# A change to a kernel

A Trainium2 kernel in Tile for eight cores. Each change is traced through the code before it is run; then its result is given, and at the end why.

## The inputs

From the reference program:

~~~python
D_MODEL = 1024
BATCH = 1
SEQ = 1024
DEPTH = 1
GRID_W = 64
CTX_LEN = 256
D_MIX = D_MODEL
D_CONV = D_MIX // 2
CONV_HEADS = 8
CONV_HEAD_DIM = D_CONV // CONV_HEADS
D_CONV_H = (CONV_HEADS // 2) * CONV_HEAD_DIM
D_SSM = D_MIX - D_CONV
SSM_GROUP = 16
SSM_GROUPS = D_SSM // SSM_GROUP
SSM_STATE = 64
D_IN = 3 * D_CONV + D_SSM
D_FF = 2816
N_MOD = 9
EPS = 1e-6
DT_MIN = 1e-3
DT_MAX = 1e-1
kernel_name = "hymba_style_conv_s5_macaron_dit_block"
_drawn_inputs = setup_float32
def setup_float32(seed: int = 0) -> dict:
    key = jax.random.key(0)
    ks = iter(jax.random.split(key, 40))
    f32 = jnp.float32
    def nrm(shape, scale):
        return scale * jax.random.normal(next(ks), shape, f32)
    def gain(shape):
        return 1.0 + nrm(shape, 0.05)
    L = DEPTH
    G, P, H = SSM_GROUPS, SSM_STATE, SSM_GROUP
    return {
        'x': nrm((BATCH, SEQ, D_MODEL), 1.0),
        'c': nrm((BATCH, D_MODEL), 1.0),
        'ctx': nrm((BATCH, CTX_LEN, D_MODEL), 1.0),
        'c_ctx': nrm((D_MODEL,), 1.0),
        'w_ada': nrm((L, D_MODEL, N_MOD * D_MODEL), 0.5 * D_MODEL ** -0.5),
        'b_ada': nrm((L, N_MOD * D_MODEL), 0.02),
        'ffn1_g_pre': gain((L, D_MODEL)),
        'ffn1_g_post': gain((L, D_MODEL)),
        'ffn1_w_gu': nrm((L, D_MODEL, 2 * D_FF), D_MODEL ** -0.5),
        'ffn1_w_down': nrm((L, D_FF, D_MODEL), D_FF ** -0.5),
        'mix_g_pre': gain((L, D_MODEL)),
        'mix_g_post': gain((L, D_MODEL)),
        'w_in': nrm((L, D_MODEL, D_IN), D_MODEL ** -0.5),
        'conv_w': nrm((L, 3, D_CONV), 3 ** -0.5),
        'ssm_lam_re': -0.5 + nrm((L, 2, G, P), 0.01),
        'ssm_lam_im': math.pi * jnp.arange(P, dtype=f32) + nrm((L, 2, G, P), 0.01),
        'ssm_log_dt': jax.random.uniform(next(ks), (L, 2, G), f32, math.log(DT_MIN), math.log(DT_MAX)),
        'ssm_b_re': nrm((L, 2, G, P, H), H ** -0.5),
        'ssm_b_im': nrm((L, 2, G, P, H), H ** -0.5),
        'ssm_c_re': nrm((L, 2, G, H, P), 0.5),
        'ssm_c_im': nrm((L, 2, G, H, P), 0.5),
        'ssm_d': nrm((L, D_SSM), 0.5),
        'w_glu': nrm((L, D_SSM, D_SSM), D_SSM ** -0.5),
        'b_glu': nrm((L, D_SSM), 0.02),
        'w_out': nrm((L, D_MIX, D_MODEL), D_MIX ** -0.5),
        'ffn2_g_pre': gain((L, D_MODEL)),
        'ffn2_g_post': gain((L, D_MODEL)),
        'ffn2_w_gu': nrm((L, D_MODEL, 2 * D_FF), D_MODEL ** -0.5),
        'ffn2_w_down': nrm((L, D_FF, D_MODEL), D_FF ** -0.5),
    }
def setup_float32(seed=0):
    import zlib
    import numpy as np
    out = dict(_drawn_inputs(seed))
    spreads = {}
    factors = {'ctx': 173.64,
     'c_ctx': 41.032,
     'ffn1_g_pre': 4.784,
     'ffn1_g_post': 6.721,
     'mix_g_post': 3.53,
     'ssm_lam_re': 200.0,
     'b_glu': 55.137,
     'ffn2_g_pre': 5.712,
     'ffn2_g_post': 7.574,
     'w_glu': 2.683,
     'ssm_lam_im': 3.648,
     'ssm_log_dt': 4.189,
     'ssm_b_re': 4.015,
     'ssm_b_im': 3.853,
     'ssm_c_re': 4.018,
     'ssm_c_im': 4.025}
    for name, (base, spread) in spreads.items():
        noise = np.random.default_rng([zlib.crc32(name.encode()), seed]).standard_normal(out[name].shape)
        drawn = base * np.exp(spread * noise) if base else spread * noise
        out[name] = jnp.asarray(drawn.astype(out[name].dtype))
    for name, factor in factors.items():
        out[name] = (out[name] * factor).astype(out[name].dtype)
    return out
def setup_inputs():
    return {k: jnp.asarray(v).astype(jnp.bfloat16) for k, v in setup_float32(0).items()}
~~~

## The kernel

This version passes the check below. Parts that the changes do not touch are left out, as marked.

~~~python
import math
import concourse.bass as bass
from concourse import mybir
from concourse.replica_groups import get_hbm_peer
BF = mybir.dt.bfloat16
F32 = mybir.dt.float32
I32 = mybir.dt.int32
AF = mybir.ActivationFunctionType
ALU = mybir.AluOpType
POOL = mybir.EngineType.Pool
P = 128
GROUPS = [list(range(8))]
EPS = 1e-6
# ... lines 14 to 16 left out
NX, NC = 128, 32
NT = NX + NC
# ... lines 19 to 36 left out
class Kernel:
    def __init__(self, tc, ins, outs, pool, psum):
        self.tc, self.nc, self.ins, self.out = tc, tc.nc, ins, outs[0]
        self.pool, self.psum = pool, psum
        self.flip = 0
    def sb(self, shape, dtype, name, tag=None, bufs=1):
        if tag is None:
            return self.pool.tile(shape, dtype, name=name)
        return self.pool.tile(shape, dtype, name=name, tag=tag, bufs=bufs)
    def ps(self, shape, dtype, tag):
        return self.psum.tile(shape, dtype, name="ps_" + tag, tag=tag)
    def exchange(self, out, src, kind, pattern):
        with self.tc.collective(replica_groups=GROUPS, shared_outs=[out], sems=1) as cc:
            inc = cc.remote_dma_broadcast_einops(out, src, remote_sem=cc.sems[0], **{kind: pattern})
            cc.wait_inc(cc.sems[0], inc, acquire=[out])
    def to_peer(self, pairs, stream):
        tc = self.tc
        with tc.collective(replica_groups=GROUPS, shared_outs=[o for o, _ in pairs], sems=len(pairs), stream=stream) as cc:
            for arm in tc.SwitchCoreId([POOL], n=128):
                peer = get_hbm_peer(arm.pa)
                for (o, src), sem in zip(pairs, cc.sems):
                    cc.remote_dma(o, src, remote_sem=sem, pid=peer.peer_pid, routing_id=peer.peer_routing_id, dma_engine_mask=peer.peer_dma_mask)
            for (o, _), sem in zip(pairs, cc.sems):
                cc.wait_inc(sem, 16, acquire=[o])
    def rsqrt(self, v, shape, name, out=None):
        nc = self.nc
        y = self.sb(shape, F32, name + "_y")[:]
        t = self.sb(shape, F32, name + "_t")[:]
        nc.vector.tensor_scalar(out=y.bitcast(I32), in0=v.bitcast(I32), scalar1=1, scalar2=None, op0=ALU.arith_shift_right)
        nc.vector.tensor_scalar(out=y.bitcast(I32), in0=y.bitcast(I32), scalar1=-1.0, scalar2=float(0x5F3759DF), op0=ALU.mult, op1=ALU.add)
        for _ in range(2):
            nc.vector.scalar_tensor_tensor(out=t, in0=y, scalar=-0.5, in1=y, op0=ALU.mult, op1=ALU.mult)
            nc.vector.tensor_tensor(out=t, in0=t, in1=v, op=ALU.mult)
            nc.vector.scalar_tensor_tensor(out=y, in0=t, scalar=1.5, in1=y, op0=ALU.add, op1=ALU.mult)
        return y
    def evac(self, out, in_):
        self.flip ^= 1
        if self.flip:
            self.nc.scalar.copy(out=out, in_=in_)
        else:
            self.nc.vector.tensor_copy(out=out, in_=in_)
    def rms_scale(self, out, sums):
        t = self.sb([P, NT], F32, "rms", "rms", 2)[:, 0 : out.shape[-1]]
        self.nc.scalar.activation(out=t, in_=sums, func=AF.Sqrt, scale=1.0 / 1024.0, bias=self.eps[:])
        with self.nc.allow_low_precision(reason="the scale multiplies bf16 activations"):
            self.nc.vector.reciprocal(out=out, in_=t)
# ... lines 83 to 96 stand in the diff
    def load_down(self, name, after=None):
        src = self.ins[name][0].rearrange("(f p) c -> p f c", p=P)
        tiles = []
        for i, (a, b) in enumerate(((0, 6), (6, 11))):
            w = self.sb([P, b - a, 1024], BF, name + str(i), "wd%d" % i)
            if i == 0:
                self.hold(w[0:1, 0, 0:1], after)
# ... lines 104 to 115 stand in the diff
            pg = self.ps([P, m], F32, "g")
            for k in range(8):
                nc.tensor.matmul(pg[:], lhsT=w[:, k, 0, cs], rhs=rhs(k, j), start=k == 0, stop=k == 7)
            pu = self.ps([P, m], F32, "u")
            for k in range(8):
                nc.tensor.matmul(pu[:], lhsT=w[:, k, 1, cs], rhs=rhs(k, j), start=k == 0, stop=k == 7)
# ... lines 122 to 127 stand in the diff
        py = self.ps([P, 2, cols.stop - cols.start], F32, "y")
        for i in range(2):
            d = 2 * j + i
            for f in range(11):
                w = wd[0][:, f] if f < 6 else wd[1][:, f - 6]
                self.nc.tensor.matmul(py[:, i, :], lhsT=w[:, d * 128 : (d + 1) * 128], rhs=act[:, f, cols], start=f == 0, stop=f == 10)
        return py
    def down(self, act, cols, wd, half):
        py = self.ps([P, 512], F32, "y")
        for f in range(11):
            w = wd[0][:, f] if f < 6 else wd[1][:, f - 6]
            self.nc.tensor.matmul(py[:], lhsT=act[:, f, cols], rhs=w[:, half * 512 : half * 512 + 512], start=f == 0, stop=f == 10)
        return py
    def add_normed(self, y, gp, x, name, next_norm):
        nc, sb = self.nc, self.sb
        V = nc.vector
        ss = sb([P, 4], F32, name + "_ss")
# ... lines 145 to 148 left out
        for i in range(2):
            sqj = sb([P, 512], BF, name + "_sq", "A", 4)
            nc.scalar.activation(out=sqj[:], in_=ys[1 - i], func=AF.Square, accum_out=ss[:, 1 - i : 2 - i])
            V.tensor_tensor(out=z[:, i], in0=ys[i], in1=gp[:, 512 * i : 512 * i + 512], op=ALU.mult)
        V.tensor_tensor(out=ss[:, 0:1], in0=ss[:, 0:1], in1=ss[:, 1:2], op=ALU.add)
        self.rms_scale(r[:, 0:1], ss[:, 0:1])
        for i in range(2):
            V.scalar_tensor_tensor(out=o[:, i], in0=z[:, i], scalar=r[:, 0:1], in1=x[:, 512 * i : 512 * i + 512], op0=ALU.mult, op1=ALU.add)
            if next_norm:
                sqj = sb([P, 512], BF, name + "_sq", "A", 4)
                nc.scalar.activation(out=sqj[:], in_=o[:, i], func=AF.Square, accum_out=ss[:, 2 + i : 3 + i])
        if not next_norm:
            return o
        V.tensor_tensor(out=ss[:, 2:3], in0=ss[:, 2:3], in1=ss[:, 3:4], op=ALU.add)
        self.rms_scale(r[:, 1:2], ss[:, 2:3])
        return o, r[:, 1:2]
    def spread(self, col, name, tag):
        bc = self.sb([P, 8, P], BF, name, tag)
        self.nc.gpsimd.tensor_copy(out=bc[:], in_=col.unsqueeze(2).to_broadcast([P, 8, P]))
        return bc
    def row_of(self, bc, ident, name):
        nc = self.nc
        o = self.sb([P, 1024], BF, name)
        for half in range(2):
            ps = self.ps([P, 4, P], F32, "u")
            for k in range(4):
                nc.tensor.matmul(ps[:, k, :], lhsT=bc[:, 4 * half + k, :], rhs=ident, start=True, stop=True)
            nc.scalar.copy(out=o[:, 512 * half : 512 * half + 512], in_=ps[:].rearrange("p k d -> p (k d)"))
        return o
    def keep_warm(self, rhs, n):
        p = self.ps([P, 512], F32, "g")
        for i in range(n):
            self.nc.tensor.matmul(p[:], lhsT=self.ones[:], rhs=rhs, start=True, stop=True)
    def build(self):
        tc, nc, ins, sb = self.tc, self.nc, self.ins, self.sb
        V = nc.vector
        pid = nc.sync.partition_id()
        hf = pid & 1
        gpid = nc.gpsimd.partition_id()
# ... lines 188 to 194 stand in the diff
        self.eps = sb([P, 1], F32, "eps")
        V.memset(self.eps[:], EPS)
        warm = sb([P, 1], F32, "warm")
        nc.scalar.activation(out=warm[:], in_=self.ones[:, 0:1], func=AF.Silu)
        vec = sb([P, P], BF, "vec")
        dtr = sb([4, 2], BF, "dtr")
        wada = sb([P, 9216], BF, "wada", "wada")[:].rearrange("p (g k c) -> p g k c", k=8, g=3)
        wa = ins["w_ada"][0].rearrange("(k p) c -> p k c", p=P)
# ... lines 203 to 208 stand in the diff
        nc.sync.dma_start(out=xp[:], in_=ins["x"][0, bass.ds(hf * -128 + 128, 128), :])
        nc.sync.dma_start(out=cc[0:32, :], in_=ins["ctx"][0, bass.ds(hf * 32, 32), :])
        nc.sync.dma_start(out=cc[32:64, :], in_=ins["ctx"][0, bass.ds(hf * -32 + 32, 32), :])
        nc.sync.dma_start(out=wada[:, 0], in_=wa[:, :, bass.ds(pid * 384, 384)])
# ... lines 213 to 221 stand in the diff
        V.memset(hor[:, 0:256], 1.0)
        V.memset(hor[:, 256:512], 0.0)
# ... lines 224 to 230 stand in the diff
            for i, r in enumerate(("re", "im")):
# ... lines 232 to 247 stand in the diff
                for k in range(8):
                    nc.tensor.matmul(pa[:, i, :], lhsT=wada[:, g, k, i * 128 : (i + 1) * 128], rhs=cs[:, k, :], start=k == 0, stop=k == 7)
            ma = sb([P, 6], F32, "ma%d" % g)
            V.tensor_copy(out=ma[:], in_=pa[:].rearrange("p i w -> p (i w)"))
            mr = sb([P, 8, 6], F32, "mr%d" % g)
            self.exchange(mr[:], ma[:], "repeat", "R p f -> S p R f")
            return mr
        def finish_ada(g, mr):
            md[g] = sb([P, 24, 2], F32, "md%d" % g)
            V.tensor_tensor(out=md[g][:], in0=mr[:].rearrange("p r (i w) -> p (r i) w", w=2), in1=vT[:, g * 24 : g * 24 + 24].unsqueeze(2).to_broadcast([P, 24, 2]), op=ALU.add)
        def pre_mods(g, w):
            gs = sb([P, 8], F32, "gs%d%d" % (g, w))
            V.scalar_tensor_tensor(out=gs[:], in0=md[g][:, 8:16, w], scalar=1.0, in1=gcols[2 * g], op0=ALU.add, op1=ALU.mult)
            sh = sb([P, 8], F32, "sh%d%d" % (g, w))
            V.tensor_copy(out=sh[:], in_=md[g][:, 0:8, w])
            return gs, sh
        def post_mods(g, w, scale):
# ... lines 265 to 327 stand in the diff
        gs1c, sh1c = pre_mods(1, 1)
        gp1x = post_mods(1, 0, 1.0)
        gs2x, sh2x = pre_mods(2, 0)
        gp2x = post_mods(2, 0, 0.5)
        GP, GS, SH = (sb([P, 8, NT], BF, n) for n in ("GP", "GS", "SH"))
        for t, vx, vc in ((GP, gp0x, gp0c), (GS, gs1x, gs1c), (SH, sh1x, sh1c)):
            nc.gpsimd.tensor_copy(out=t[:, :, NC:NT], in_=vx[:].unsqueeze(2).to_broadcast([P, 8, NX]))
            nc.gpsimd.tensor_copy(out=t[:, :, 0:NC], in_=vc[:].unsqueeze(2).to_broadcast([P, 8, NC]))
        bcs = self.spread(gp1x[:], "gp1bc", "row_bc"), self.spread(gp2x[:], "gp2bc", "xo")
        wi = ins["w_in"][0].rearrange("(k p) c -> p k c", p=P)
        win = [None] * 4
        wglu = None
        def load_win(sec, slot, after=None):
            w = sb([P, 6144 if slot else 4096], BF, "win%d" % sec, "gu%d" % slot)
            self.hold(w[0:1, 0:1], after)
# ... lines 343 to 347 left out
        rc1 = sb([P, 8, NT], BF, "rc1", "rc")
        self.to_peer([(rc1[:], snd1[:])], "f1")
        w = load_win(0, 3, rc1[0:1, 0, 0:1])
        wglu = w[:, 4096:6144].rearrange("p (k c) -> p k c", k=4)
        nc.sync.dma_start(out=wglu, in_=ins["w_glu"][0].rearrange("(k p) c -> p k c", p=P))
        wout = sb([P, 8, 1024], BF, "wout", "wada")
        self.hold(wout[0:1, 0, 0:1], rc1[0:1, 0, 0:1])
        nc.sync.dma_start(out=wout[:], in_=ins["w_out"][0].rearrange("(k p) c -> p k c", p=P))
        with tc.manual_schedule(engines={mybir.EngineType.PE, mybir.EngineType.DVE, mybir.EngineType.Activation}):
            y1 = sb([P, 8, NT], BF, "y1", "y")
            z = sb([P, 8, NT], BF, "z", "r_z")
            x1 = xT
            h = sb([P, 8, NT], BF, "h")
            sq = sb([P, 8, NT], BF, "sq", "n_pr")
            tot = self.ps([P, NT], F32, "m")
            def add_sums(tot, ks):
                for i in ks:
                    nc.tensor.matmul(tot[:], lhsT=self.ones[:], rhs=sq[:, i, :], start=i == 0, stop=i == 7)
            for j in range(4):
                k = slice(2 * j, 2 * j + 2)
                py = self.down_t(act, slice(0, NT), wd1, j)
                V.tensor_tensor(out=y1[:, k, :], in0=rc1[:, k, :], in1=py[:], op=ALU.add)
                nc.scalar.activation(out=sq[:, k, :], in_=y1[:, k, :], func=AF.Square)
# ... lines 371 to 435 left out
            for b in range(2):
                sl = slice(64 * b, 64 * b + 64)
# ... lines 438 to 446 left out
            for half in range(2):
                pt = self.ps([P, 4, P], BF, "m")
# ... lines 449 to 470 left out
            for th in range(2):
                pt = self.ps([64, 4, 128], F32, "u")
# ... lines 473 to 483 left out
            for b in range(2):
                sl = slice(64 * b, 64 * b + 64)
# ... lines 486 to 496 left out
            for m in range(4):
# ... lines 498 to 500 left out
                nc.scalar.activation(out=sg[:, m, :], in_=pz[:], func=AF.Tanh, bias=bgl[:, m : m + 1])
                V.scalar_tensor_tensor(out=mixv[:, 4 + m], in0=sg[:, m], scalar=1.0, in1=mixr[:, 4 + m], op0=ALU.add, op1=ALU.mult)
            self.preload(AF.Sqrt, sg[0:1, 3, 0:1])
            for k in range(4, 8):
                w_out(k)
            self.keep_warm(wout[:, 0, 0:512], 20)
            x2, rx2 = self.add_normed(lambda i: po[i][:], gp1row, x1t, "m2", True)
            self.preload(AF.Silu, rx2[0:1])
            H2 = sb([P, 2, 8, NX], BF, "H2", "XT")
            x2f = x2[:].rearrange("p i d -> p (i d)")
            diag = sb([P, P], BF, "diag")
            V.tensor_scalar(out=diag[:], in0=ident[:], scalar1=rx2, scalar2=None, op0=ALU.mult)
            pts = []
            for half in range(2):
                pt = self.ps([P, 4, P], F32, "m")
                for k in range(4):
                    kk = 4 * half + k
                    nc.tensor.matmul(pt[:, k, :], lhsT=x2f[:, kk * 128 : (kk + 1) * 128], rhs=diag[:], start=True, stop=True)
                pts.append(pt)
            for k in range(4):
                nc.scalar.activation(out=H2[:, 0, k + 4, :], in_=pts[1][:, k, :], func=AF.Identity, scale=gs2x[:, k + 4 : k + 5], bias=sh2x[:, k + 4 : k + 5])
                V.tensor_scalar(out=H2[:, 0, k, :], in0=pts[0][:, k, :], scalar1=gs2x[:, k : k + 1], scalar2=sh2x[:, k : k + 1], op0=ALU.mult, op1=ALU.add)
        self.to_peer([(H2[:, 1], H2[:, 0])], "gather")
        wgu2.append(self.load_gu("ffn2_w_gu", hf, 3, H2[0:1, 1, 0, 0:1]))
        wd2 = self.load_down("ffn2_w_down", H2[0:1, 1, 0, 0:1])
        with tc.manual_schedule(engines={mybir.EngineType.PE}):
            act = self.gate_up(lambda k, j: H2[:, :, k, :] if j is None else H2[:, j, k, :], NX, wgu2)
        snd2 = sb([P, 1024], BF, "snd2", "own")
        for half in range(2):
            py = self.down(act, slice(NX, 2 * NX), wd2, half)
            self.evac(snd2[:, 512 * half : 512 * half + 512], py[:])
# ... lines 532 to 534 left out
        def y_half(i):
            py = self.down(act, slice(0, NX), wd2, i)
            V.tensor_tensor(out=y2[:, i], in0=rc2[:, 512 * i : 512 * i + 512], in1=py[:], op=ALU.add)
            return y2[:, i]
        x3 = self.add_normed(y_half, gp2row, x2[:].rearrange("p i d -> p (i d)"), "m3", False)
        for i in range(2):
# ... lines 541 to 546 stand in the diff
        def tt(o, a, b, op):
            V.tensor_tensor(out=o, in0=a, in1=b, op=op)
        def ts(o, a, s1, s2, o0, o1):
            V.tensor_scalar(out=o, in0=a, scalar1=s1, scalar2=s2, op0=o0, op1=o1) if s2 is not None else V.tensor_scalar(out=o, in0=a, scalar1=s1, scalar2=None, op0=o0)
        self.selB = sb([64, 4, 240], BF, "selB")
        nc.gpsimd.memset(self.selB[:], 0.0)
        nc.gpsimd.tensor_copy(out=self.selB[:, :, 112:128], in_=ident[0:64, 0:64].rearrange("p (g h) -> p g h", g=4))
        self.selT = sb([P, 8, 112], BF, "selT")
        nc.gpsimd.memset(self.selT[:], 0.0)
        nc.gpsimd.tensor_scalar(out=self.selT[:, :, 48:64], in0=ident[:].rearrange("p (t h) -> p t h", t=8), scalar1=0.5, scalar2=None, op0=ALU.mult)
        dg = self.dg = sb([64, 5, 64], BF, "dg")
        cw = sb([64, 5], F32, "cw")
        mh = s2T[0:64, 23:24]
        V.tensor_copy(out=cw[:, 0:1], in_=s2T[0:64, 21:22])
        V.tensor_scalar(out=cw[:, 1:3], in0=s2T[0:64, 20:23:2], scalar1=mh, scalar2=None, op0=ALU.mult)
# ... lines 562 to 574 stand in the diff
            if add:
                ts(dst, src, add, None, ALU.add, None)
            elif dst is not src:
                V.tensor_copy(out=dst, in_=src)
            ts(t[:], dst, MAGIC, None, ALU.add, None)
            ts(t[:], t[:], MAGIC, None, ALU.subtract, None)
            tt(dst, dst, t[:], ALU.subtract)
        self.nfr = 0
        ph = s4("ph")
# ... lines 584 to 606 stand in the diff
        V.tensor_copy(out=p8[:], in_=fs[:, :, 10])
        s160 = lambda n: sb([P, 4, 160], F32, "t_" + n, *(("A", 4) if n in ("np", "f1", "f2") else ()))
        np_, f1, f2 = s160("np"), s160("f1"), s160("f2")
        tt(np_[:], p8[:].unsqueeze(2).to_broadcast([P, 4, 160]), nv[:].unsqueeze(1).to_broadcast([P, 4, 160]), ALU.mult)
        self.sinT, self.cosT, self.nsinT = (sb([P, 4, 160], BF, "t_" + n) for n in ("sin", "cos", "nsin"))
# ... lines 612 to 617 stand in the diff
        nc.scalar.activation(out=sn[:], in_=fs[:], func=AF.Sin, scale=SIN_SCALE)
        nc.scalar.activation(out=cs[:], in_=fc[:], func=AF.Sin, scale=SIN_SCALE)
        nc.scalar.activation(out=sh2[:], in_=phs[:], func=AF.Sin, scale=SIN_SCALE / 2.0)
        nc.scalar.activation(out=self.sinT[:], in_=f1[:], func=AF.Sin, scale=SIN_SCALE)
        nc.scalar.activation(out=self.cosT[:], in_=f2[:], func=AF.Sin, scale=SIN_SCALE)
        nc.scalar.activation(out=self.nsinT[:], in_=f1[:], func=AF.Sin, scale=-SIN_SCALE)
        self.rho = sb([P, 4, 160], F32, "rho")
        nc.gpsimd.tensor_copy(out=self.rho[:], in_=mag[:, :, 10:11].to_broadcast([P, 4, 160]))
        nc.gpsimd.memset(self.rho[:, :, 0:1], 0.0)
# ... lines 627 to 632 stand in the diff
        V.scalar_tensor_tensor(out=t1[:], in0=sh2[:], scalar=-2.0, in1=sh2[:], op0=ALU.mult, op1=ALU.mult)
        tt(re1[:], t0[:], t1[:], ALU.add)
        V.tensor_copy(out=im1[:], in_=Li[:, :, 9])
        den = s4("den")
        tt(t0[:], lr, lr, ALU.mult)
        tt(t1[:], li, li, ALU.mult)
        tt(den[:], t0[:], t1[:], ALU.add)
        V.reciprocal(out=den[:], in_=den[:])
        cr, ci = s4("cr"), s4("ci")
        tt(t0[:], re1[:], lr, ALU.mult)
        tt(t1[:], im1[:], li, ALU.mult)
        tt(cr[:], t0[:], t1[:], ALU.add)
        tt(cr[:], cr[:], den[:], ALU.mult)
        tt(t0[:], im1[:], lr, ALU.mult)
        tt(t1[:], re1[:], li, ALU.mult)
        tt(ci[:], t0[:], t1[:], ALU.subtract)
        tt(ci[:], ci[:], den[:], ALU.mult)
        b16 = lambda x: x.unsqueeze(2).to_broadcast([P, 4, 16])
        s16 = lambda n: sb([P, 4, 16], F32, "b_" + n)
        Br, Bi, u0, u1 = s16("Br"), s16("Bi"), s16("u0"), s16("u1")
        tt(u0[:], braw[0][:], b16(cr[:]), ALU.mult)
        tt(u1[:], braw[1][:], b16(ci[:]), ALU.mult)
        tt(Br[:], u0[:], u1[:], ALU.subtract)
        tt(u0[:], braw[1][:], b16(cr[:]), ALU.mult)
        tt(u1[:], braw[0][:], b16(ci[:]), ALU.mult)
        tt(Bi[:], u0[:], u1[:], ALU.add)
        C = []
        for i in range(2):
            pt = self.ps([P, 64], BF, "m")
            nc.tensor.transpose(pt[:], craw[i][:].rearrange("q d p -> q (d p)"), ident[0:64, 0:64])
            c = sb([P, 4, 16], F32, "C%d" % i)
            V.tensor_copy(out=c[:].rearrange("p g h -> p (g h)"), in_=pt[:])
            C.append(c)
        def products(lre, lim, x, y, nm):
            bl = lambda t: t.unsqueeze(3).to_broadcast([P, 4, 9, 16])
            bx = lambda t: t[:].unsqueeze(2).to_broadcast([P, 4, 9, 16])
            q = [sb([P, 4, 9, 16], F32, "cm_%s%d" % (nm, i), "A", 4) for i in range(4)]
# ... lines 670 to 681 stand in the diff
                for g in range(4):
# ... lines 683 to 688 stand in the diff
            nc.gpsimd.memset(w[:], 0.0)
        fl = lambda t: t.rearrange("p g n h -> p g (n h)")
        for r, o in ((F, 8), (B, 0)):
# ... lines 692 to 701 stand in the diff
        for gg in range(2):
            g = 2 * half + gg
            for s in range(8):
                for i, (z, w) in enumerate(((Zr, self.W[0]), (Zi, self.W[1]))):
                    self.nc.tensor.matmul(pm[:, gg, :], lhsT=z[:, g, 112 - 16 * s : 240 - 16 * s], rhs=w[:, g, 8 - s : 16 - s, :].rearrange("p t h -> p (t h)"), start=s == 0 and i == 0, stop=s == 7 and i == 1)
        return pm
    def chunk_matrix(self, pm, ident, s2T, half):
        if half == 0:
            self.M = self.sb([P, 4, P], BF, "Mx")
        for gg in range(2):
            g = 2 * half + gg
            self.nc.vector.scalar_tensor_tensor(out=self.M[:, g, :], in0=ident[:], scalar=s2T[:, 24 + g : 25 + g], in1=pm[:, gg, :], op0=ALU.mult, op1=ALU.add)
    def state_inputs(self, Uf, j):
        nc, sb = self.nc, self.sb
        v = []
        for i, tag in enumerate(("g", "u")):
            p = self.ps([P, 2, 160], F32, tag)
            for gg in range(2):
                g = 2 * j + gg
                nc.tensor.matmul(p[0:64, gg, :], lhsT=self.BL[i][:, g, 0:64], rhs=Uf[:, g, :], start=True, stop=True)
                for c in (slice(0, 32), slice(32, 160)):
                    nc.tensor.matmul(p[64:128, gg, c], lhsT=self.BL[i][:, g, 64:128], rhs=Uf[:, g, c][:, ::-1], start=True, stop=True)
            o = sb([P, 2, 160], BF, "v%d%d" % (i, j))
            nc.scalar.copy(out=o[:], in_=p[:])
            v.append(o)
        return v
    def rotate(self, v, j, i, E):
        gs = slice(2 * j, 2 * j + 2)
        ta, tb = (self.sb([P, 2, 160], BF, "rot%d%d%s" % (i, j, n), "rot", 8) for n in "ab")
        E.tensor_tensor(out=ta[:], in0=v[i][:], in1=self.cosT[:, gs], op=ALU.mult)
        E.tensor_tensor(out=tb[:], in0=v[1 - i][:], in1=(self.nsinT if i else self.sinT)[:, gs], op=ALU.mult)
        E.tensor_tensor(out=ta[:], in0=ta[:], in1=tb[:], op=ALU.add)
        return ta
    def scan(self, t, j, i):
        g = self.sb([P, 2, 160], BF, "gs%d%d" % (i, j))
        fl = lambda x: x.rearrange("p g n -> p (g n)")
        self.nc.vector.tensor_tensor_scan(out=fl(g[:]), data0=fl(self.rho[:, 2 * j : 2 * j + 2]), data1=fl(t[:]), initial=0.0, op0=ALU.mult, op1=ALU.add)
        return g
    def unrotate(self, gs, j, E):
        p = self.sb([P, 4, 2, 128], BF, "prd%d" % j, ("n_pr", "r_z")[j])
        gr, gi = (g[:, :, 31:159] for g in gs)
# ... lines 743 to 746 left out
    def readout(self, Uf, st, yg, j):
        nc = self.nc
        py = self.ps([P, 2, 128], F32, "y")
# ... lines 750 to 758 left out
    with tc.tile_pool(name="sb", bufs=1) as pool, tc.tile_pool(name="ps", bufs=2, space=bass.MemoryType.PSUM) as psum:
        with tc.manual_schedule(engines={mybir.EngineType.SP}):
            Kernel(tc, ins, outs, pool, psum).build()
~~~

## The check

Each version is built for the chip and then run in the instruction-level simulator with its race detector on. The run must end, and the outputs must be finite and agree with the reference within bounds. A version can fail by a data race, a semaphore race, a deadlock, NaN or inf, wrong values, a read of memory that it has not written, or a refusal by the build. The simulator fills memory that was never written with NaN and refuses most reads of bytes that still belong to an earlier tile. Tile gives a tile its slot at its first write; tiles of one tag take their slots in the order in which the code first writes them, while other ready work may be reordered; a deadlock over slots is found when the kernel is built. The race detector takes semaphore waits and drains, with what follows from them, as order. Queue order serves between TensorE's matmuls and transposes, except in the row-tile case below; on another engine it does not order a compute instruction's write after an earlier compute instruction's read, whatever the distance. It also counts as data races, when nothing orders them, two engines on one PSUM bank and 32-partition quadrant, reads included; two matmuls from different row tiles of one tiling mode into one bank and quadrant; and two Pool instructions in which different Q7 cores both read or both write the same 16 partitions, the cores being counted from each operand's start partition. A wait on an engine's compute instruction covers its earlier compute instructions. Most reads of SBUF or PSUM bytes last written under another tensor's name are refused, padding included.

## Change 1, to the kernel above

~~~diff
--- before.py
+++ after.py
@@ -83,14 +83,14 @@
     def preload(self, func, after):
         t = self.sb([1, 1], F32, "preload", "preload", 2)
         self.nc.scalar.activation(out=t[:], in_=after, func=func, scale=0.0, bias=self.eps[0:1, :])
-    def hold(self, tile_elem, after):
+    def hold(self, tile_elem, after, engine=None):
         if after is not None:
-            self.nc.gpsimd.tensor_copy(out=tile_elem, in_=after)
-    def load_gu(self, name, h, i, after=None):
+            (engine or self.nc.gpsimd).tensor_copy(out=tile_elem, in_=after)
+    def load_gu(self, name, h, i, after=None, engine=None):
         src = self.ins[name][0].rearrange("(k p) c -> p k c", p=P)
         a, b = FG[i]
         w = self.sb([P, 8, 2, 128 * (b - a)], BF, name + str(i), "gu%d" % i)
-        self.hold(w[0:1, 0, 0, 0:1], after)
+        self.hold(w[0:1, 0, 0, 0:1], after, engine)
         for j in range(2):
             self.nc.sync.dma_start(out=w[:, :, j, :], in_=src[:, :, bass.ds(h * 1408 + (j * 2816 + a * 128), 128 * (b - a))])
         return w
@@ -104,12 +104,12 @@
             self.nc.sync.dma_start(out=w[:], in_=src[:, a:b, :])
             tiles.append(w)
         return tiles
-    def gate_up(self, rhs, n, wgu):
+    def gate_up(self, rhs, n, wgu, then=None):
         nc = self.nc
         act = self.sb([P, 11, 2 * NT], BF, "ffn_act", "ffn_act")
         work = [(i, f, j) for j in (0, 1) for i in (0,) for f in range(*FG[0])]
         work += [(i, f, None) for i in (1, 2, 3) for f in range(*FG[i])]
-        for i, f, j in work:
+        for step, (i, f, j) in enumerate(work):
             w, a = wgu[i], FG[i][0]
             cs = slice((f - a) * 128, (f - a) * 128 + 128)
             m, o = (2 * n, 0) if j is None else (n, j * n)
@@ -122,6 +122,8 @@
             sg = self.sb([P, 2 * NT], BF, "ffn_sg", "ffn_sg", 2)
             nc.scalar.activation(out=sg[:, 0:m], in_=pg[:], func=AF.Silu)
             nc.vector.tensor_tensor(out=act[:, f, o : o + m], in0=sg[:, 0:m], in1=pu[:], op=ALU.mult)
+            for fn in (then or {}).get(step, ()):
+                fn()
         self.preload(AF.Sqrt, act[0:1, 10, 0:1])
         return act
     def down_t(self, act, cols, wd, j):
@@ -188,7 +190,7 @@
         ident = sb([P, P], BF, "ident")
         nc.gpsimd.memset(ident[:], 0.0)
         nc.gpsimd.affine_select(out=ident[:], in_=ident[:], pattern=[[-1, P]], base=0, channel_multiplier=1, compare_op=ALU.not_equal, fill=1.0)
-        st2 = sb([64, P], BF, "st2")
+        st2 = sb([32, P], BF, "st2")
         V.memset(st2[:], 0.0)
         self.ones = sb([P, P], BF, "ones")
         V.memset(self.ones[:], 1.0)
@@ -203,6 +205,9 @@
         a, q = nc.scalar, nc.gpsimd
         a.dma_start(out=st2[0:8, :], in_=ins["c"][0, :].rearrange("(k p) -> k p", p=P))
         a.dma_start(out=st2[8:16, :], in_=ins["c_ctx"][:].rearrange("(k p) -> k p", p=P))
+        a.dma_start(out=dtr[:], in_=ins["ssm_log_dt"][0].rearrange("d g -> g d"))
+        a.dma_start(out=vec[120:124, :], in_=ins["ssm_lam_re"][0].rearrange("d g p -> g d p"))
+        a.dma_start(out=vec[124:128, :], in_=ins["ssm_lam_im"][0].rearrange("d g p -> g d p"))
         xo, xp = sb([P, 1024], BF, "xo", "xo"), sb([P, 1024], BF, "xp", "own")
         cc = sb([64, 1024], BF, "cc", "y")
         nc.sync.dma_start(out=xo[:], in_=ins["x"][0, bass.ds(hf * 128, 128), :])
@@ -213,9 +218,7 @@
         q.dma_start(out=vec[0:72, :], in_=ins["b_ada"][0, :].rearrange("(k p) -> k p", p=P))
         gains = ["ffn1_g_pre", "ffn1_g_post", "mix_g_pre", "mix_g_post", "ffn2_g_pre", "ffn2_g_post"]
         for i, nm in enumerate(gains):
-            (nc.sync if i < 2 else q).dma_start(out=vec[72 + 8 * i : 80 + 8 * i, :], in_=ins[nm][0, :].rearrange("(k p) -> k p", p=P))
-        q.dma_start(out=vec[120:124, :], in_=ins["ssm_lam_re"][0].rearrange("d g p -> g d p"))
-        q.dma_start(out=vec[124:128, :], in_=ins["ssm_lam_im"][0].rearrange("d g p -> g d p"))
+            (nc.sync if i < 4 else q).dma_start(out=vec[72 + 8 * i : 80 + 8 * i, :], in_=ins[nm][0, :].rearrange("(k p) -> k p", p=P))
         wgu1 = [self.load_gu("ffn1_w_gu", hf, 0)]
         nc.sync.dma_start(out=st2[16:20, :], in_=ins["b_glu"][0, :].rearrange("(k p) -> k p", p=P))
         hor = sb([1, 512], BF, "hor", "A", 4)
@@ -224,7 +227,6 @@
         nc.sync.dma_start(out=st2[20:23, 0:64], in_=ins["conv_w"][0, :, bass.ds(pid * 64, 64)])
         nc.sync.dma_start(out=st2[23:24, 0:64], in_=hor[:, bass.ds(pid * 64, 64)])
         nc.sync.dma_start(out=st2[24:28, :], in_=ins["ssm_d"][0, :].rearrange("(g h) -> g h", h=16).unsqueeze(1).to_broadcast([4, 8, 16]))
-        nc.sync.dma_start(out=dtr[:], in_=ins["ssm_log_dt"][0].rearrange("d g -> g d"))
         braw = [sb([P, 4, 16], BF, "braw%d" % i) for i in range(2)]
         craw = [sb([64, 2, 64], BF, "craw%d" % i) for i in range(2)]
         def load_rest(md0):
@@ -232,16 +234,11 @@
                 for d in range(2):
                     nc.sync.dma_start(out=braw[i][64 * d : 64 * d + 64, :, :], in_=ins["ssm_b_" + r][0, d].rearrange("g p h -> p g h"))
                 nc.sync.dma_start(out=craw[i][:], in_=ins["ssm_c_" + r][0].rearrange("d g h p -> (g h) d p"))
-            wgu1.append(self.load_gu("ffn1_w_gu", hf, 1, md0))
+            wgu1.append(self.load_gu("ffn1_w_gu", hf, 1, md0, V))
+            wgu1.extend(self.load_gu("ffn1_w_gu", hf, i) for i in (2, 3))
             for g in (1, 2):
                 nc.sync.dma_start(out=wada[:, g], in_=wa[:, :, bass.ds(pid * 384 + g * 3072, 384)])
-            wgu1.extend(self.load_gu("ffn1_w_gu", hf, i) for i in (2, 3))
             return self.load_down("ffn1_w_down")
-        pt = self.ps([P, 64], BF, "m")
-        nc.tensor.transpose(pt[:, 0:16], st2[0:16, :], ident[0:16, 0:16])
-        cs = sb([P, 8, 2], BF, "cs")
-        nc.scalar.activation(out=cs[:], in_=pt[:, 0:16].rearrange("p (w k) -> p k w", w=2), func=AF.Silu)
-        md = [None] * 3
         def ada(g):
             pa = self.ps([P, 3, 2], F32, "m")
             for i in range(3):
@@ -265,63 +262,89 @@
             gp = sb([P, 8], F32, "gp%d%d" % (g, w))
             V.scalar_tensor_tensor(out=gp[:], in0=md[g][:, 16:24, w], scalar=scale, in1=gcols[2 * g + 1], op0=ALU.mult, op1=ALU.mult)
             return gp
-        vT = sb([P, P], F32, "vT")
-        gcols = [vT[:, 72 + 8 * i : 80 + 8 * i] for i in range(6)]
-        mr0 = ada(0)
-        ss = sb([P, 3], F32, "ss")
-        V.memset(ss[:], 1.0)
-        rows = [(xo, 128), (xp, 128), (cc, 64)]
-        for i, (t, n) in enumerate(rows):
-            sqj = sb([P, 1024], BF, "sqj", "A", 4)
-            nc.scalar.activation(out=sqj[0:n, :], in_=t[0:n, :], func=AF.Square, accum_out=ss[0:n, i : i + 1])
-        V.tensor_scalar(out=ss[:], in0=ss[:], scalar1=1.0 / 1024.0, scalar2=EPS, op0=ALU.mult, op1=ALU.add)
-        rr = self.rsqrt(ss[:], [P, 3], "rr")
-        XT = sb([P, 8, 2, NT], BF, "XT", "XT")
-        def transpose8(src, n, sink):
-            for half in range(2):
-                pt = self.ps([P, 4, P], BF, "m")
-                for k in range(4):
-                    kk = half * 4 + k
-                    nc.tensor.transpose(pt[:, k, 0:n], src[0:n, kk * 128 : (kk + 1) * 128], ident[0:n, 0:n])
-                sink(slice(half * 4, half * 4 + 4), pt)
-        for i, (t, n) in enumerate(rows):
-            xn = sb([P, 1024], BF, "xn", "A", 4)
-            V.tensor_scalar(out=xn[0:n, :], in0=t[0:n, :], scalar1=rr[0:n, i : i + 1], scalar2=None, op0=ALU.mult)
-            if i < 2:
-                transpose8(xn, n, lambda k, p, i=i: self.evac(XT[:, k, i, NC:NT], p[:]))
-            else:
-                transpose8(xn, n, lambda k, p: self.evac(XT[:, k, :, 0:NC], p[:, :, 0:64].rearrange("p k (j t) -> p k j t", j=2)))
-        pv = self.ps([P, P], BF, "m")
-        nc.tensor.transpose(pv[:], vec[:], ident[:])
-        V.tensor_copy(out=vT[:], in_=pv[:])
-        finish_ada(0, mr0)
-        gs0x, sh0x = pre_mods(0, 0)
-        gs0c, sh0c = pre_mods(0, 1)
-        for k in range(8):
-            for sl, gs, sh in ((slice(NC, NT), gs0x, sh0x), (slice(0, NC), gs0c, sh0c)):
-                if k in (3, 6):
-                    nc.scalar.activation(out=XT[:, k, :, sl], in_=XT[:, k, :, sl], func=AF.Identity, scale=gs[:, k : k + 1], bias=sh[:, k : k + 1])
+        with tc.manual_schedule(engines={mybir.EngineType.PE}):
+            self.keep_warm(self.ones[:], 32)
+            pt = self.ps([P, 16], BF, "g")
+            nc.tensor.transpose(pt[:], st2[0:16, :], ident[0:16, 0:16])
+            cs = sb([P, 8, 2], BF, "cs")
+            md = [None] * 3
+            st3 = sb([4, P], BF, "st3")
+            V.tensor_copy(out=st3[:].rearrange("g (d p) -> g d p", d=2), in_=dtr[:].unsqueeze(2).to_broadcast([4, 2, 64]))
+            pdt = self.ps([P, 4], BF, "u")
+            nc.tensor.transpose(pdt[:], st3[:], ident[0:4, 0:4])
+            ss = sb([P, 3], F32, "ss")
+            rows = [(xo, 128), (xp, 128), (cc, 64)]
+            for i, (t, n) in enumerate(rows):
+                sqj = sb([P, 1024], BF, "sqj", "A", 4)
+                if i == 1:
+                    V.scalar_tensor_tensor(out=sqj[0:n, :], in0=t[0:n, :], scalar=1.0, in1=t[0:n, :], op0=ALU.mult, op1=ALU.mult, accum_out=ss[0:n, i : i + 1])
                 else:
-                    V.tensor_scalar(out=XT[:, k, :, sl], in0=XT[:, k, :, sl], scalar1=gs[:, k : k + 1], scalar2=sh[:, k : k + 1], op0=ALU.mult, op1=ALU.add)
-        gp0x, gp0c = post_mods(0, 0, 0.5), post_mods(0, 1, 0.5)
-        wd1 = load_rest(md[0][0:1, 0, 0:1])
-        V.tensor_copy(out=st2[32:33, 0:1], in_=XT[0:1, 7, 0, 0:1])
-        V.tensor_copy(out=st2[32:36, :].rearrange("g (d p) -> g d p", d=2), in_=dtr[:].unsqueeze(2).to_broadcast([4, 2, 64]))
-        pt = self.ps([P, 64], BF, "m")
-        nc.tensor.transpose(pt[:, 0:36], st2[0:36, :], ident[0:36, 0:36])
-        s2T = sb([P, 36], F32, "s2T")
-        V.tensor_copy(out=s2T[:], in_=pt[:, 0:36])
-        mr1, mr2 = ada(1), ada(2)
-        xT = sb([P, 8, NT], BF, "xT")
-        transpose8(xo, 128, lambda k, p: self.evac(xT[:, k, NC:NT], p[:]))
-        transpose8(cc, 32, lambda k, p: self.evac(xT[:, k, 0:NC], p[:, :, 0:32]))
-        self.ssm_params(ident, vT, s2T, braw, craw)
-        selB, selT = self.selB, self.selT
-        act = self.gate_up(lambda k, j: XT[:, k].rearrange("p j t -> p (j t)") if j is None else XT[:, k, j], NT, wgu1)
-        snd1 = sb([P, 8, NT], BF, "snd1", "own")
-        for j in range(4):
-            py = self.down_t(act, slice(NT, 2 * NT), wd1, j)
-            self.evac(snd1[:, 2 * j : 2 * j + 2, :], py[:])
+                    nc.scalar.activation(out=sqj[0:n, :], in_=t[0:n, :], func=AF.Square, accum_out=ss[0:n, i : i + 1])
+                if i == 0:
+                    nc.scalar.activation(out=cs[:], in_=pt[:].rearrange("p (w k) -> p k w", w=2), func=AF.Silu)
+            vT = sb([P, P], F32, "vT")
+            gcols = [vT[:, 72 + 8 * i : 80 + 8 * i] for i in range(6)]
+            pv = self.ps([P, P], BF, "y")
+            nc.tensor.transpose(pv[:], vec[:], ident[:])
+            V.tensor_copy(out=vT[:], in_=pv[:])
+            V.tensor_scalar(out=ss[:], in0=ss[:], scalar1=1.0 / 1024.0, scalar2=EPS, op0=ALU.mult, op1=ALU.add)
+            rr = self.rsqrt(ss[:], [P, 3], "rr")
+            mr0 = ada(0)
+            self.ssm_decay(vT, pdt)
+            XT = sb([P, 8, 2, NT], BF, "XT", "XT")
+            def transpose8(src, n, sink):
+                for half in range(2):
+                    pt = self.ps([P, 4, P], BF, "m")
+                    for k in range(4):
+                        kk = half * 4 + k
+                        nc.tensor.transpose(pt[:, k, 0:n], src[0:n, kk * 128 : (kk + 1) * 128], ident[0:n, 0:n])
+                    sink(slice(half * 4, half * 4 + 4), pt)
+            for i, (t, n) in enumerate(rows):
+                xn = sb([P, 1024], BF, "xn", "A", 4)
+                V.tensor_scalar(out=xn[0:n, :], in0=t[0:n, :], scalar1=rr[0:n, i : i + 1], scalar2=None, op0=ALU.mult)
+                if i < 2:
+                    transpose8(xn, n, lambda k, p, i=i: self.evac(XT[:, k, i, NC:NT], p[:]))
+                else:
+                    transpose8(xn, n, lambda k, p: self.evac(XT[:, k, :, 0:NC], p[:, :, 0:64].rearrange("p k (j t) -> p k j t", j=2)))
+            self.keep_warm(self.ones[:], 8)
+            wd1 = load_rest(mr0[0:1, 0, 0:1])
+            finish_ada(0, mr0)
+            gs0x, sh0x = pre_mods(0, 0)
+            gs0c, sh0c = pre_mods(0, 1)
+            for k in range(8):
+                for sl, gs, sh in ((slice(NC, NT), gs0x, sh0x), (slice(0, NC), gs0c, sh0c)):
+                    if k in (3, 6):
+                        nc.scalar.activation(out=XT[:, k, :, sl], in_=XT[:, k, :, sl], func=AF.Identity, scale=gs[:, k : k + 1], bias=sh[:, k : k + 1])
+                    else:
+                        V.tensor_scalar(out=XT[:, k, :, sl], in0=XT[:, k, :, sl], scalar1=gs[:, k : k + 1], scalar2=sh[:, k : k + 1], op0=ALU.mult, op1=ALU.add)
+            s2T = sb([P, 28], F32, "s2T")
+            xT = sb([P, 8, NT], BF, "xT")
+            gp0, late = [], []
+            def small_vectors():
+                pt = self.ps([P, 28], BF, "m")
+                nc.tensor.transpose(pt[:], st2[0:28, :], ident[0:28, 0:28])
+                V.tensor_copy(out=s2T[:], in_=pt[:])
+            params = self.ssm_params(ident, vT, s2T, braw, craw)
+            part = lambda: next(params)
+            then = {
+                1: [lambda: gp0.extend(post_mods(0, w, 0.5) for w in (0, 1)), small_vectors, part],
+                2: [lambda: transpose8(xo, 128, lambda k, p: self.evac(xT[:, k, NC:NT], p[:]))],
+                3: [lambda: transpose8(cc, 32, lambda k, p: self.evac(xT[:, k, 0:NC], p[:, :, 0:32])), part],
+                4: [part],
+                5: [part],
+                6: [part],
+                8: [part],
+                9: [part, lambda: late.append(ada(1))],
+                10: [part, lambda: late.append(ada(2))],
+                11: [part],
+            }
+            act = self.gate_up(lambda k, j: XT[:, k].rearrange("p j t -> p (j t)") if j is None else XT[:, k, j], NT, wgu1, then)
+            (gp0x, gp0c), (mr1, mr2) = gp0, late
+            selB, selT = self.selB, self.selT
+            snd1 = sb([P, 8, NT], BF, "snd1", "own")
+            for j in range(4):
+                py = self.down_t(act, slice(NT, 2 * NT), wd1, j)
+                self.evac(snd1[:, 2 * j : 2 * j + 2, :], py[:])
         finish_ada(1, mr1)
         finish_ada(2, mr2)
         gs1x, sh1x = pre_mods(1, 0)
@@ -541,6 +564,22 @@
             oall = sb([P, 8, 512], BF, "oall%d" % i, ("wada", "gu1")[i])
             self.exchange(oall[:], x3[:, i], "repeat", "R p f -> S p R f")
             nc.sync.dma_start(out=self.out[0, :, 512 * i : 512 * i + 512].rearrange("(r t) d -> t r d", t=128), in_=oall[:])
+    def ssm_decay(self, vT, pdt):
+        nc, sb = self.nc, self.sb
+        G = nc.gpsimd
+        dt, self.a, self.b = (sb([P, 4], F32, "p_" + n) for n in ("dt", "a", "b"))
+        kv = self.kv = sb([P, 11], F32, "kv")
+        G.iota(kv[0:64, 0:9], pattern=[[1, 9]], base=0, channel_multiplier=0, allow_small_or_imprecise_dtypes=True)
+        G.iota(kv[64:128, 0:9], pattern=[[-1, 9]], base=8, channel_multiplier=0, allow_small_or_imprecise_dtypes=True)
+        G.memset(kv[:, 9:10], 1.0)
+        G.memset(kv[:, 10:11], 8.0)
+        nc.scalar.activation(out=dt[:], in_=pdt[:], func=AF.Exp)
+        G.tensor_tensor(out=self.a[:], in0=vT[:, 120:124], in1=dt[:], op=ALU.mult)
+        ka, self.mag = (sb([P, 4, 11], F32, "q_" + n) for n in ("ka", "mag"))
+        G.tensor_tensor(out=ka[:], in0=self.a[:].unsqueeze(2).to_broadcast([P, 4, 11]), in1=kv[:].unsqueeze(1).to_broadcast([P, 4, 11]), op=ALU.mult)
+        nc.scalar.activation(out=self.mag[:], in_=ka[:], func=AF.Exp)
+        self.preload(AF.Silu, self.mag[0:1, 0, 0:1])
+        G.tensor_tensor(out=self.b[:], in0=vT[:, 124:128], in1=dt[:], op=ALU.mult)
     def ssm_params(self, ident, vT, s2T, braw, craw):
         nc, sb = self.nc, self.sb
         V = nc.vector
@@ -562,13 +601,9 @@
         V.tensor_tensor(out=cw[:, 3:5], in0=s2T[0:64, 20:23:2], in1=cw[:, 1:3], op=ALU.subtract)
         for i in range(5):
             V.tensor_scalar(out=dg[:, i, :], in0=ident[0:64, 0:64], scalar1=cw[:, i : i + 1], scalar2=None, op0=ALU.mult)
-        lr, li, ldt = vT[:, 120:124], vT[:, 124:128], s2T[:, 32:36]
+        lr, li = vT[:, 120:124], vT[:, 124:128]
         s4 = lambda n: sb([P, 4], F32, "p_" + n)
-        dt = s4("dt")
-        nc.scalar.activation(out=dt[:], in_=ldt, func=AF.Exp)
-        a, b = s4("a"), s4("b")
-        tt(a[:], lr, dt[:], ALU.mult)
-        tt(b[:], li, dt[:], ALU.mult)
+        a, b, mag = self.a, self.b, self.mag
         def frac(dst, src, add, scratch=None):
             t = scratch if scratch is not None else sb(list(dst.shape), F32, "fr%d" % self.nfr, "fr%d" % dst.shape[-1], 1)
             self.nfr += 1
@@ -584,23 +619,16 @@
         ts(ph[:], b[:], 1.0 / TWO_PI, None, ALU.mult, None)
         phs = s4("phs")
         frac(phs[:], ph[:], 0)
-        kv = sb([P, 11], F32, "kv")
-        nc.gpsimd.iota(kv[0:64, 0:9], pattern=[[1, 9]], base=0, channel_multiplier=0, allow_small_or_imprecise_dtypes=True)
-        nc.gpsimd.iota(kv[64:128, 0:9], pattern=[[-1, 9]], base=8, channel_multiplier=0, allow_small_or_imprecise_dtypes=True)
-        nc.gpsimd.memset(kv[:, 9:10], 1.0)
-        nc.gpsimd.memset(kv[:, 10:11], 8.0)
         b49 = lambda x: x.unsqueeze(2).to_broadcast([P, 4, 11])
-        k49 = kv[:].unsqueeze(1).to_broadcast([P, 4, 11])
+        k49 = self.kv[:].unsqueeze(1).to_broadcast([P, 4, 11])
         s9 = lambda n: sb([P, 4, 11], F32, "q_" + n)
-        ka, kp = s9("ka"), s9("kp")
-        tt(ka[:], b49(a[:]), k49, ALU.mult)
+        kp = s9("kp")
         tt(kp[:], b49(phs[:]), k49, ALU.mult)
-        mag = s9("mag")
-        nc.scalar.activation(out=mag[:], in_=ka[:], func=AF.Exp)
         fs, fc = s9("fs"), s9("fc")
         frac(fs[:], kp[:], 0)
         frac(fc[:], kp[:], 0.25)
         sn, cs = s9("sn"), s9("cs")
+        yield
         nv = sb([P, 160], F32, "nv")
         nc.gpsimd.iota(nv[:], pattern=[[1, 160]], base=0, channel_multiplier=0, allow_small_or_imprecise_dtypes=True)
         p8 = s4("p8")
@@ -612,6 +640,7 @@
         f0 = sb([P, 4, 160], F32, "t_f0", "A", 4)
         frac(f1[:], np_[:], 0, f0)
         frac(f2[:], np_[:], 0.25, f0)
+        yield
         tanh_a = s4("tha")
         sh2 = s4("sh2")
         nc.scalar.activation(out=tanh_a[:], in_=a[:], func=AF.Tanh, scale=0.5)
@@ -627,6 +656,7 @@
         Lr, Li = s9("Lr"), s9("Li")
         tt(Lr[:], mag[:], cs[:], ALU.mult)
         tt(Li[:], mag[:], sn[:], ALU.mult)
+        yield
         re1, im1, t0, t1 = s4("re1"), s4("im1"), s4("t0"), s4("t1")
         V.scalar_tensor_tensor(out=t0[:], in0=mag[:, :, 9], scalar=1.0, in1=tanh_a[:], op0=ALU.add, op1=ALU.mult)
         tt(t0[:], t0[:], cs[:, :, 9], ALU.mult)
@@ -670,12 +700,21 @@
             for o, l, v in ((q[0], lre, x), (q[1], lim, y), (q[2], lim, x), (q[3], lre, y)):
                 V.tensor_tensor(out=o[:], in0=bl(l), in1=bx(v), op=ALU.mult)
             return q
+        yield
         F, B = slice(0, 64), slice(64, 128)
         q = products(Lr[:, :, 0:9][:, :, ::-1], Li[:, :, 0:9][:, :, ::-1], Br, Bi, "b")
-        self.BL = []
+        bls = []
         for i in range(2):
             bl = sb([P, 4, 9, 16], BF, "BQ%d" % i)
             V.tensor_tensor(out=bl[:], in0=q[2 * i][:], in1=q[2 * i + 1][:], op=ALU.add if i else ALU.subtract)
+            bls.append(bl)
+        self.Z = sb([P, 4, 240], BF, "Zr"), sb([P, 4, 240], BF, "Zi")
+        for z, src in zip(self.Z, (Br, Bi)):
+            nc.gpsimd.memset(z[:], 0.0)
+            nc.gpsimd.tensor_copy(out=z[:, :, 112:128], in_=src[:])
+        yield
+        self.BL = []
+        for i, bl in enumerate(bls):
             pt = self.ps([P, 2, 4, P], BF, "m")
             o = sb([P, 4, P], BF, "BLT%d" % i)
             for d in range(2):
@@ -683,6 +722,7 @@
                     nc.tensor.transpose(pt[:, d, g, :], bl[:, g, 1 - d : 9 - d].rearrange("p s h -> p (s h)"), ident[:])
                 nc.scalar.copy(out=o[:, :, 64 * d : 64 * d + 64], in_=pt[:, d, :, 64 * d : 64 * d + 64])
             self.BL.append(o)
+        yield
         q = products(Lr[:, :, 0:9], Li[:, :, 0:9], C[0], C[1], "c")
         W = [sb([P, 4, 17, 16], BF, "W%d" % i) for i in range(2)]
         for w in W:
@@ -692,10 +732,7 @@
             V.tensor_tensor(out=W[0][r, :, o : o + 9], in0=q[0][r], in1=q[1][r], op=ALU.subtract)
             V.scalar_tensor_tensor(out=fl(W[1][r, :, o : o + 9]), in0=fl(q[2][r]), scalar=-1.0, in1=fl(q[3][r]), op0=ALU.mult, op1=ALU.subtract)
         self.W = W
-        self.Z = sb([P, 4, 240], BF, "Zr"), sb([P, 4, 240], BF, "Zi")
-        for z, src in zip(self.Z, (Br, Bi)):
-            nc.gpsimd.memset(z[:], 0.0)
-            nc.gpsimd.tensor_copy(out=z[:, :, 112:128], in_=src[:])
+        yield
     def within_chunk(self, half):
         Zr, Zi = self.Z
         pm = self.ps([P, 2, P], F32, "g")
~~~

### Trace

1. The diff, hunk by hunk:
 - `hold` and `load_gu` gain `engine`; the one-element write into tags gu0..gu3 may move off Pool.
 - `gate_up` gains `then`; after step `step` it calls the listed functions.
 - `st2` shrinks from 64 to 32 rows.
 - The loads of `dtr` and `vec[120:128]` move to the Activation queue; gains 2 and 3 move to SP.
 - `load_rest`: gu1's hold goes to VectorE; gu2 and gu3 load before `wada` groups 1 and 2; the old first transpose goes.
 - The front part of `build` is put under `manual_schedule` for PE, with PSUM tags g, u, y, m, a new `st3` and `pdt`, `s2T` of 28 columns, and a `then` table over steps 1 to 11.
 - New `ssm_decay`: `kv`, `a`, `b`, `mag`, mostly on Pool.
 - `ssm_params` drops those and becomes a generator with several `yield` lines; `Z` moves up.

2. `hold` with `engine`. `(engine or self.nc.gpsimd).tensor_copy(out=tile_elem, in_=after)` gets `V` only from `wgu1.append(self.load_gu("ffn1_w_gu", hf, 1, md0, V))`. The source is `mr0[0:1, 0, 0:1]`, F32 in SBUF, written by the exchange, which acquires `mr`. The destination is a bf16 element in SBUF. VectorE may do this, and the DMA that follows overwrites the element after it under Tile's dependency. The hold is legal.

3. `st2` with 32 rows. Rows written: 0:8, 8:16, 16:20, 20:23, 23:24, 24:28, all below 32, after `V.memset(st2[:], 0.0)`. `small_vectors` transposes `st2[0:28, :]` into `[P, 28]`. Readers of `s2T`: columns 16 to 19, columns 20 to 23, and `24 + g` up to 27. Column 32 was read only by `ldt`, which is removed. All indices fit 28.

4. `st3` and `pdt`. `st3[:]` is `[4, 128]`, filled in full by the copy from `dtr`, which the DMA writes in full (`[4, 2]` from `"d g -> g d"`; four groups are held as in `vec[120:124]`). The transpose gives `[128, 4]` bf16. `dt` is `Exp` of it, read by ScalarE from PSUM, which is allowed. Pool's `G.tensor_tensor` reads `vT`, `dt`, `kv`, all in SBUF. No Pool operand lies in PSUM, so rule 3 of the Trainium skill's page "PSUM — Partial Sum Buffer" is kept.

5. `vec` and `kv`. Rows 0:72, 72:120 (six gains of 8) and 120:128 are filled, 128 rows in all, before `pv` is transposed. `kv` columns 0:9 are written for both halves, column 9 and column 10 by memset. In `ssm_params` the names `a, b, mag = self.a, self.b, self.mag` and `self.kv` are set because `ssm_decay` runs before the generator is first advanced.

6. `load_rest` order. The question is whether `wada` groups 1 and 2 arrive for `ada(1)`. The slot holds all three groups, `wada[:, g]` is written by DMA, and the matmuls of `ada(1)` are traced later, at step 9, so Tile sees a read after a write. The order holds in the traced program.

7. `gate_up` steps. `FG` is on lines left out. `work` has 2·len(FG[0]) + (11 − len(FG[0])) entries, provided that the groups cover the 11 column blocks that `act` and the down products read; that is 11 + len(FG[0]), at least 12. From the slots, `4096` for slot 0 and `6144` for the others against 2048 columns a block, the groups are 2, 3, 3, 3 and there are 13 steps, 0 to 12. Either way steps 1 through 11 all occur, and every key of `then` is taken.

8. PSUM in the interleave. Step 1's `fn` uses tag m for the s2T transpose, steps 2 and 3 use m in `transpose8`, the C transposes and BL transposes use m, and the `ada` groups use m; g and u serve the gate pair. Each tile is evacuated in the function that writes it. In `ada`, three groups of 8 matmuls run one after another in one bank, so no second `first_mm` falls inside an open group.

9. The generator calls. `params = self.ssm_params(...)` now makes a generator, since the function holds `yield`; nothing runs until `part = lambda: next(params)`. Each `part` advances it once. How many times may it be advanced?
 - yield 1: after `sn, cs = s9("sn"), s9("cs")`.
 - yield 2: after `frac(f2[:], np_[:], 0.25, f0)`.
 - yield 3: after `tt(Li[:], mag[:], sn[:], ALU.mult)`.
 - yield 4: after `products` is defined, before `F, B = ...`.
 - yield 5: after the `self.Z` copies.
 - yield 6: after the loop that appends to `self.BL`.
 - yield 7: after `self.W = W`.
 The rest of the function's lines are printed in the listing or in these hunks. The old version was called as a plain function whose effects were needed, so its unchanged lines hold no further `yield`. The total is seven, and after the seventh the next line is `def within_chunk`, so the function body is over.

10. The calls in `then`: step 1 has one `part`, steps 3, 4, 5, 6, 8 one each, steps 9, 10 and 11 one each. That is 1, 3, 4, 5, 6, 8, 9, 10, 11: nine. Running them:
 - step 1 stops at yield 1, step 3 at yield 2, step 4 at yield 3;
 - step 5 stops at yield 4, step 6 at yield 5, step 8 at yield 6;
 - step 9 stops at yield 7, with `self.W` set, then `ada(1)` is traced;
 - step 10 resumes after yield 7, reaches the end of the function, and `next(params)` raises `StopIteration`.

11. Is the exception swallowed? `next(params)` has no default value. It is raised in the lambda, called as `fn()` in the body of `for fn in (then or {}).get(step, ()):`. A `for` loop ends on `StopIteration` only from its own iterator, not from its body. `gate_up` is not a generator and has no `try`. In `build` the call sits in a `with`, and no printed line catches it. So the trace of the kernel stops at step 10, before `late.append(ada(2))` and before `(mr1, mr2) = gp0, late` style unpacking is reached.

12. A check of the count from the hunk headers, since the finding rests on it. The hunk at 670 goes from 12 to 21 lines: ten added, one removed, two of the added being `yield`. The hunk at 683 adds one line, a `yield`; the hunk at 692 removes four and adds one `yield`. The hunks at 584, 612 and 627 hold one each. Seven stands.

13. Weighing. The data movement changes traced above close: row ranges, names and engines fit. The failure of step 10 is in the Python that constructs the program, is met on every schedule, and comes before any race or value can be examined. The forecast is that the build ends in an exception, nearest to a refusal by the build.

Verdict before the run: the build refuses it (chance of passing: 4 in 100).

### Result

The version was refused by the build.

~~~text
AssertionError: matmul output free dimension mismatch: expected 128 (rhs free dimension), but got 512
~~~

## Trying a fix

The message's 512 is the output: `keep_warm` opens `p` as `[P, 512]` and passes `p[:]`. The 128 is the moving operand `self.ones[:]`, `[P, P]`, passed by the new `self.keep_warm(self.ones[:], 32)`, ahead of every generator call; the later call with 8 has the same slip, while `wout[:, 0, 0:512]` fits. The output must follow `rhs.shape[-1]`, which `keep_warm` can supply for all callers. Two printed faults remain behind it. Steps 9 to 11 of the trace count seven yields against nine advances; all work is done at the seventh, so the calls at 10 and 11 must go. The change also drops `V.memset(ss[:], 1.0)`, yet `cc` fills only 64 partitions of column 2 before `ss[:]` is read whole; that column needs its fill.

~~~diff
--- before.py
+++ after.py
@@ -181,5 +181,5 @@
         p = self.ps([P, 512], F32, "g")
         for i in range(n):
-            self.nc.tensor.matmul(p[:], lhsT=self.ones[:], rhs=rhs, start=True, stop=True)
+            self.nc.tensor.matmul(p[:, 0 : rhs.shape[-1]], lhsT=self.ones[:], rhs=rhs, start=True, stop=True)
     def build(self):
         tc, nc, ins, sb = self.tc, self.nc, self.ins, self.sb
@@ -274,4 +274,5 @@
             nc.tensor.transpose(pdt[:], st3[:], ident[0:4, 0:4])
             ss = sb([P, 3], F32, "ss")
+            V.memset(ss[:, 2:3], 1.0)
             rows = [(xo, 128), (xp, 128), (cc, 64)]
             for i, (t, n) in enumerate(rows):
@@ -336,6 +337,5 @@
                 8: [part],
                 9: [part, lambda: late.append(ada(1))],
-                10: [part, lambda: late.append(ada(2))],
-                11: [part],
+                10: [lambda: late.append(ada(2))],
             }
             act = self.gate_up(lambda k, j: XT[:, k].rearrange("p j t -> p (j t)") if j is None else XT[:, k, j], NT, wgu1, then)
~~~

Both new warm-up calls then write 128 columns and the old one 512. Seven advances, at steps 1, 3, 4, 5, 6, 8 and 9, meet seven yields, and `self.W` is set before the trace leaves step 9. Column 2 of `ss` is wholly written, and no tile grows. The main risk is another fault in the untried front part: the VectorE `accum_out`, or a wait cycle under the fixed TensorE order. A pass is somewhat more likely than not. Chance of passing: 66 in 100.

The patched version passed the check.

The run confirms that the patched version builds and passes the check; it was not run on a chip. The patch cures the mismatch by slicing the output to the operand's width, and the warm-up calls stay. It gives up only two generator calls with no work left. That the changes at steps 10 and 11 and the fill of `ss` column 2 were needed rests on the code, as no run tested either alone.

## Why change 1 failed

The deciding rule, equal free sizes of output and moving operand, comes from the message. The Trainium skill's page "TensorE: Matmul & The Clock Gate" agrees: a matmul computes `lhsT.T @ rhs`, so the output has as many columns as `rhs`. Before the change, the one printed caller passed a slice as wide as the helper's tile.

Two rules decide the faults behind it. `next` without a default raises `StopIteration` on an exhausted generator, and a `for` loop does not absorb that from its body. Most instructions may read only bytes that were written, and the removed memset had covered the rows that the sums leave out.

On a chip. The build refuses this version, so no program exists and nothing reaches a chip.

The trace in hindsight. The forecast of a refusal was right, but by a wrong cause: the deciding steps 9 to 13 rest on an exhausted generator, whereas the build stopped earlier, at a `keep_warm` call that no step examined.

False: step 11, "So the trace of the kernel stops at step 10". The counts of steps 9, 10 and 12 hold: the calls at keys 1, 3, 4, 5, 6, 8 and 9 reach yields 1 to 7, and the `part` at key 10 is the eighth call.

Correction: the build stopped before `gate_up` was called. The exhaustion is a second fault that no run showed; the patched version drops both surplus calls. Step 7 inferred `FG`, which is left out, from the slot sizes.

Step 1, which lists the diff hunk by hunk, leaves out the new `keep_warm` calls and the removal of `V.memset(ss[:], 1.0)`, so the words of step 13, "row ranges, names and engines fit", were not checked for `ss`. That removal is a third fault that no run showed; the patched version fills column 2 again.

To carry over. When a change gives an existing helper a new operand, put that operand's shape into every fixed size inside the helper, even where the helper's own lines are unchanged.
